# A change to a kernel

A Trainium2 kernel in Tile. Each change is traced through the code before it is run; then its result is given, and at the end why.

## The inputs

From the reference program:

~~~python
D_MODEL = 1024
BATCH = 1
SEQ = 1024
DEPTH = 2
GDN_HEADS = 4
GDN_DK = 128
GDN_DV = 128
CONV_WIDTH = 4
GDN_CHUNK = 64
ATT_HEADS = 4
ATT_DH = 128
IDX_HEADS = 4
IDX_DH = 64
TOPK_MAX = 256
Q_BLOCK = 128
GLA_HEADS = 4
GLA_DK = D_MODEL // 2 // GLA_HEADS
GLA_DV = D_MODEL // GLA_HEADS
GLA_RANK = 16
GLA_TAU = 16.0
GLA_CHUNK = 64
N_GROUPS = 4
EXPERTS_PER_GROUP = 8
N_EXPERTS = N_GROUPS * EXPERTS_PER_GROUP
TOP_K_EXPERTS = 2
D_EXPERT = 512
MOE_BLOCK = 128
ROPE_THETA = 10000.0
EPS = 1e-6
GDN_QK = GDN_HEADS * GDN_DK
GDN_V = GDN_HEADS * GDN_DV
ATT_W = ATT_HEADS * ATT_DH
EVEN_SPLITS = [GDN_QK, GDN_QK, GDN_V, GDN_V, GDN_HEADS, GDN_HEADS,
               ATT_W, ATT_W, ATT_W, IDX_HEADS * IDX_DH, IDX_DH, IDX_HEADS]
EVEN_IN = int(sum(EVEN_SPLITS))
EVEN_MIX = GDN_V + ATT_W
ODD_SPLITS = [GLA_HEADS * GLA_DK, GLA_HEADS * GLA_DK, GLA_HEADS * GLA_DV,
              GLA_HEADS * GLA_DV, GLA_RANK]
ODD_IN = int(sum(ODD_SPLITS))
ODD_MIX = GLA_HEADS * GLA_DV
~~~

The reference program's inputs, by name, type and shape:

~~~text
x: float32 [1, 1024, 1024]
c: float32 [1, 1024]
positions: int32 [1, 1024]
ada_w: float32 [2, 1024, 6144]
ada_b: float32 [2, 6144]
norm_mix: float32 [2, 1024]
norm_ffn: float32 [2, 1024]
even_w_in: float32 [1, 1024, 3916]
gdn_conv_w: float32 [1, 4, 1536]
gdn_a_log: float32 [1, 4]
gdn_dt_bias: float32 [1, 4]
gdn_out_norm: float32 [1, 128]
even_w_out: float32 [1, 1024, 1024]
gla_w_in: float32 [1, 1024, 3088]
gla_w_gate2: float32 [1, 16, 512]
gla_b_gate2: float32 [1, 512]
gla_out_norm: float32 [1, 256]
gla_w_out: float32 [1, 1024, 1024]
router_group_w: float32 [2, 1024, 4]
router_group_b: float32 [2, 4]
router_exp_w: float32 [2, 4, 1024, 8]
router_exp_b: float32 [2, 4, 8]
exp_w1: float32 [2, 32, 1024, 512]
exp_w3: float32 [2, 32, 1024, 512]
exp_w2: float32 [2, 32, 512, 1024]
final_norm: float32 [1024]
~~~

## The kernel

This version passes the check below. Parts that the changes do not touch are left out, as marked.

~~~python
import math
from contextlib import ExitStack
import numpy as np
import concourse.bass as bass
import concourse.tile as tile
from concourse import mybir
F32 = mybir.dt.float32
F32R = mybir.dt.float32r
BF = mybir.dt.bfloat16
I32 = mybir.dt.int32
I16 = mybir.dt.int16
U8 = mybir.dt.uint8
AF = mybir.ActivationFunctionType
OP = mybir.AluOpType
AX = mybir.AxisListType
PSUM = bass.MemoryType.PSUM
DRAM = bass.MemoryType.DRAM
P = 128
T = 1024
NT = T // P
D = 1024
KD = D // P
NE = 32
NX = 15
EPS = 1e-6
NEG = -1e30
F4 = [P, 4, P]
def bcast(ap, n):
    return bass.AP(tensor=ap.tensor, offset=ap.offset, ap=[[0, n]] + [list(x) for x in ap.ap])
def merge(gens):
    gens = list(gens)
    while gens:
        gens = [g for g in gens if next(g, g) is not g]
        yield
def chain(gens):
    for g in gens:
        yield from g
def take_turns(gens):
    gens = list(gens)
    while gens:
        g = gens.pop(0)
        if next(g, g) is not g:
            gens.append(g)
            yield
def run(gen):
    for _ in gen:
        pass
def as4(p):
    return p.rearrange("p (h t) -> p h t", h=4)
def col4(x):
    return x[:, :, None].to_broadcast(F4)
class Trunk:
    def __init__(self, tc, ctx, d, out):
        self.tc, self.nc, self.ctx, self.d, self.out = tc, tc.nc, ctx, d, out
        self.cp = ctx.enter_context(tc.tile_pool(name="const", bufs=1))
        self.dram = ctx.enter_context(tc.tile_pool(name="scratch", bufs=1, space=DRAM))
        v = tc.nc.vector
        self.tt, self.ts, self.stt, self.red = v.tensor_tensor, v.tensor_scalar, v.scalar_tensor_tensor, v.tensor_reduce
        self.act, self.mm, self.tr = tc.nc.scalar.activation, tc.nc.tensor.matmul, tc.nc.tensor.transpose
    def pool(self, st, name, bufs=1, **kw):
        return st.enter_context(self.tc.tile_pool(name=name, bufs=bufs, reuse_waits="tile", **kw))
    def psum(self, st, name):
        return self.pool(st, name, space=PSUM)
    def state(self):
        self.x1 = self.dram.tile([T, D], F32, name="x1")
        self.hbuf = self.dram.tile([T, D], F32, name="hbuf")
        self.ybuf = self.dram.tile([2 * T, D], F32, name="ybuf")
        self.x2 = self.dram.tile([T, D], F32, name="x2")
        self.obuf = self.dram.tile([T, D], F32, name="obuf")
    def mm3(self, ps, a, b, first, last):
        (ah, al), (bh, bl) = a, b
        self.mm(ps, ah, bh, start=first, stop=False)
        self.mm(ps, ah, bl, start=False, stop=False)
        self.mm(ps, al, bh, start=False, stop=last)
    def rsqrt(self, pool, out, ss, scale, eps, name):
        n = ss.shape[-1]
        y = pool.tile([P, n], F32, name=name + "y", bufs=2)
        t = pool.tile([P, n], F32, name=name + "t", bufs=2)
# ... lines 79 to 81 left out
        for _ in range(3):
            if n == 1:
                self.stt(t, out, y, out, op0=OP.mult, op1=OP.mult)
            else:
                self.tt(t, out, out, op=OP.mult)
                self.tt(t, t, y, op=OP.mult)
            self.ts(t, t, -0.5, 1.5, op0=OP.mult, op1=OP.add)
            self.tt(out, out, t, op=OP.mult)
    def four(self, p, lhs, rhs):
        for h in range(4):
            self.mm(p[:, h * P:(h + 1) * P], lhs[:, h], rhs[:, h], start=True, stop=True)
    def flip4(self, p, x):
        for h in range(4):
            self.tr(p[:, h * P:(h + 1) * P], x[:, h], self.ident)
    def constants(self):
        nc, cp, ts, tt = self.nc, self.cp, self.ts, self.tt
        with self.tc.tile_pool(name="cinit", bufs=1) as p:
            jp = p.tile([P, P], I32, name="jp")
            nc.gpsimd.iota(jp, pattern=[[1, P]], base=0, channel_multiplier=-1)
            row = p.tile([P, P], I32, name="row")
            col = p.tile([P, P], I32, name="col")
            nc.gpsimd.iota(row, pattern=[[0, P]], base=0, channel_multiplier=1)
            nc.gpsimd.iota(col, pattern=[[1, P]], base=0, channel_multiplier=0)
            self.ident, self.tri, self.low, self.upp = (cp.tile([P, P], F32, name=n) for n in ("ident", "tri", "low", "upp"))
            for t, op in ((self.ident, OP.is_equal), (self.tri, OP.is_ge), (self.low, OP.is_lt), (self.upp, OP.is_gt)):
                ts(t, jp, 0.0, None, op0=op)
            self.ones = cp.tile([P, P], F32, name="ones")
            nc.vector.memset(self.ones, 1.0)
            xr = p.tile([P, P], I32, name="xr")
            tt(xr, row, col, op=OP.bitwise_xor)
            xf = p.tile([P, P], F32, name="xf")
            nc.vector.tensor_copy(xf, xr)
            self.mU = cp.tile([P, 7, P], U8, name="mU")
            t = p.tile([P, P], F32, name="t")
# ... lines 116 to 122 left out
            ii = p.tile([P, 1], I32, name="ii")
            ts(ii, row[:, :1], 7, None, op0=OP.bitwise_and)
            iif = p.tile([P, 1], F32, name="iif")
            nc.vector.tensor_copy(iif, ii)
            ci = p.tile([P, 8], F32, name="ci")
# ... lines 128 to 130 left out
            self.io128 = cp.tile([P, P], BF, name="io128")
            nc.vector.tensor_copy(self.io128, col)
            self.io8, self.io8m, self.pcol = (cp.tile([P, n], F32, name=x) for n, x in ((8, "io8"), (8, "io8m"), (1, "pcol")))
# ... lines 134 to 136 left out
    def rope_tables(self, cp):
        nc, ts, stt = self.nc, self.ts, self.stt
        inv = (np.float32(1.0) / np.power(np.float32(10000.0), np.arange(0, 128, 2, dtype=np.float32) / np.float32(128))).astype(np.float32)
        self.cos = cp.tile([P, NT, 64], F32, name="cos")
        self.sin = cp.tile([P, NT, 64], F32, name="sin")
        with self.tc.tile_pool(name="rinit", bufs=1) as p:
            pos = p.tile([P, NT], I32, name="pos")
            nc.scalar.dma_start(pos, self.d["positions"].rearrange("b (i p) -> p (b i)", p=P))
            posf = p.tile([P, NT], F32, name="posf")
            nc.vector.tensor_copy(posf, pos)
            iv = p.tile([P, 64], F32, name="iv")
            for j in range(64):
                nc.gpsimd.memset(iv[:, j:j + 1], float(inv[j]))
            ang = p.tile([P, NT, 64], F32, name="ang")
# ... lines 151 to 155 left out
            for dst, sh, add in ((self.sin, 0.0, 0.0), (self.cos, 0.25, math.pi / 2)):
                n = p.tile([P, NT * 64], F32, name="n")
                r = p.tile([P, NT * 64], F32, name="r")
# ... lines 159 to 163 left out
                stt(r, n, -c3, r, op0=OP.mult, op1=OP.add)
                ts(r, r, add, 3.1415925, op0=OP.add, op1=OP.min)
                ts(r, r, -3.1415925, None, op0=OP.max)
                self.act(dst.rearrange("p a b -> p (a b)"), r, AF.Sin)
    def cond_setup(self):
        nc, cp = self.nc, self.cp
        c = cp.tile([P, KD], F32, name="ccol")
        nc.scalar.dma_start(c, self.d["c"].rearrange("b (k p) -> p (b k)", p=P))
        s = cp.tile([P, KD], F32, name="csil")
        self.act(s, c, AF.Silu)
        nc.vector.tensor_copy(self.cond, s[:, :, None].to_broadcast([P, KD, 32]))
        self.COL = {}
        self.mods = self.dram.tile([2, 6 * D], F32, name="mods")
    def ada_steps(self, rounds, wp, pp, load, wait):
        nc, cp = self.nc, self.cp
        n, total = 0, 2 * KD * len(rounds)
        w = load(0)
        for layer, g in rounds:
            bias = wp.tile([P, 512], F32, name="adab", bufs=1)
# ... lines 183 to 185 left out
            ps = pp.tile([P, 512], F32, name="ada", bufs=1)
            for k in range(KD):
                for u in range(2):
                    n += 1
                    ahead = load(n) if n < total else None
                    for j in range(2):
                        q = 32 * (2 * u + j)
# ... lines 193 to 198 left out
            self.tt(mr, ps, bias, op=OP.add)
            for _ in range(wait):
                yield
            if g:
# ... lines 203 to 206 left out
            pt = pp.tile([P, 512], F32, name="ada", bufs=1)
            for c in range(4):
                self.tr(pt[:, c * P:(c + 1) * P], mr[:, c * P:(c + 1) * P], self.ident)
            col = cp.tile([P, 4, 4], F32, name=f"col{layer}{g}")
            nc.vector.tensor_copy(col, pt.rearrange("p (c j r) -> p j c r", c=4, j=4)[:, :, :, 0])
            self.COL[layer, g] = col
    def ada_tile(self, i, rounds):
        (layer, g), (k, u) = rounds[i // (2 * KD)], divmod(i % (2 * KD), 2)
        c0 = g * 2048 + u * 1024
        return self.d["ada_w"][layer, k * P:(k + 1) * P, c0:c0 + 1024]
    def mod_col(self, layer, v):
        g, j = divmod(2 * v, 4)
        return self.COL[layer, g][:, j:j + 2].rearrange("p j c -> p (j c)")
    def mod_row(self, layer, v):
        return bcast(self.mods[layer, v * D:(v + 1) * D], P)
    def normalise(self, sp, xs, junk):
        n = len(xs)
        ss = sp.tile([P, n], F32, name="nss", bufs=2)
        rs = sp.tile([P, n], F32, name="nrs", bufs=2)
        for j, x in enumerate(xs):
            self.act(junk, x, AF.Square, accum_out=ss[:, j:j + 1])
        self.rsqrt(sp, rs, ss, 1.0 / D, EPS, "nr")
        for j, x in enumerate(xs):
            self.ts(x, x, rs[:, j:j + 1], None, op0=OP.mult)
    def mixer_norm(self, layer, get, sp, pp, tag, hh, hl):
        nc, act = self.nc, self.act
        gcol = sp.tile([P, KD], F32, name="gcol")
        nc.scalar.dma_start(gcol, self.d["norm_mix"][layer].rearrange("(k p) -> p k", p=P))
        a = sp.tile([P, KD], F32, name="acol")
        sh, sc = self.mod_col(layer, 0), self.mod_col(layer, 1)
        self.stt(a, sc, 1.0, gcol, op0=OP.add, op1=OP.mult)
        for i0 in range(0, NT, 2):
            for n, y in enumerate(get(i0)):
                i = i0 + n
                hf = sp.tile([P, KD, P], F32, name="nhf", bufs=2)
                for u in range(2):
                    pt = pp.tile([P, 512], F32, name=tag, bufs=2)
# ... lines 244 to 246 left out
                    for c in range(4):
                        k = u * 4 + c
                        if c % 2:
                            act(hf[:, k], pt[:, c * P:(c + 1) * P], AF.Identity, scale=a[:, k:k + 1], bias=sh[:, k:k + 1])
                        else:
                            self.ts(hf[:, k], pt[:, c * P:(c + 1) * P], a[:, k:k + 1], sh[:, k:k + 1], op0=OP.mult, op1=OP.add)
                sl = slice(i * P, (i + 1) * P)
# ... lines 254 to 256 left out
    def load_group(self, wp, w, c0, cols, width):
        v = w.rearrange("(k p) n -> p k n", p=P)
        hi = wp.tile([P, KD, width], F32R, name="whi", bufs=2)
        lo = wp.tile([P, KD, width], F32R, name="wlo", bufs=2)
        for h in range(4):
            ks = slice(2 * h, 2 * h + 2)
            raw = wp.tile([P, 2, width], F32, name="wraw", bufs=3)
            self.nc.sync.dma_start(raw[:, :, :cols], v[:, ks, c0:c0 + cols])
            self.act(hi[:, ks, :cols], raw[:, :, :cols], AF.Copy)
            self.tt(lo[:, ks, :cols], raw[:, :, :cols], hi[:, ks, :cols].bitcast(F32), op=OP.subtract)
        return hi, lo
    def tok_proj(self, pp, hT, w, i, cols):
        (hh, hl), (hi, lo) = hT, w
        ps = pp.tile([P, 512], F32, name="pj", bufs=3)
        sl = slice(i * P, (i + 1) * P)
        for k in range(KD):
            self.mm3(ps[:, :cols], (hh[:, k, sl], hl[:, k, sl]), (hi[:, k, :cols], lo[:, k, :cols]), k == 0, k == KD - 1)
        return ps
    def chan_proj(self, pp, hT, w, c, u):
        (hh, hl), (hi, lo) = hT, w
        ps = pp.tile([P, 512], F32, name="pj", bufs=3)
        sl, cc = slice(u * 512, (u + 1) * 512), slice(c * P, (c + 1) * P)
        for k in range(KD):
            self.mm3(ps, (hi[:, k, cc], lo[:, k, cc]), (hh[:, k, sl], hl[:, k, sl]), k == 0, k == KD - 1)
        return ps
    def load_cols(self, r, pp, tag, rows, n, dst):
        self.nc.scalar.dma_start(r, rows)
        pt = pp.tile([P, 512], F32, name=tag, bufs=2)
        self.tr(pt[:, :n], r, self.ident[:n, :n])
        self.nc.vector.tensor_copy(dst, pt[:, :n])
    def even_keep(self, st):
        nc = self.nc
        kp = self.pool(st, "keep0")
        self.cond = kp.tile([P, KD, 32], F32, name="cond")
        self.blk = kp.tile([P, 16], F32, name="blk")
        self.in8 = kp.tile([P, 8], F32, name="in8")
        self.at8 = kp.tile([P, 8], U8, name="at8")
        self.same8 = kp.tile([P, P], F32, name="same8")
        self.ab = kp.tile([P, NT, 8], F32, name="ab")
        self.gdec = {n: kp.tile([P, NT, 4], F32, name="g" + n) for n in ("g", "beta", "nbeta")}
        self.gexp = kp.tile([P, 3, NT, 4], F32, name="gexp")
        self.nm = {}
        for i in range(NT):
            S = (i + 1) * P
            self.nm[i] = kp.tile([P, S], BF, name=f"nm{i}")
# ... lines 302 to 305 left out
    def even_inproj(self):
# ... lines 307 to 309 left out
        self.qkvT = self.dram.tile([12, P, T], F32, name="qkvT")
        self.zs = self.dram.tile([T, 512], F32, name="zs")
        self.vb = self.dram.tile([T, 512], F32, name="vb")
        self.qbT = self.dram.tile([4, P, T], F32, name="qbT")
        self.kbT = self.dram.tile([4, P, T], F32, name="kbT")
        W = 324
# ... lines 316 to 320 left out
        pp = self.psum(s3, "psA")
        hT = hh, hl = hp.tile([P, KD, T], F32R, name="hh"), hp.tile([P, KD, T], F32R, name="hl")
# ... lines 323 to 325 left out
        for i in range(NT):
            x = xp.tile([P, D], F32, name=f"x{i}")
            nc.sync.dma_start(x, d["x"][0, i * P:(i + 1) * P, :])
            xs.append(x)
        junk = xp.tile([P, D], BF, name="junk")
        wide = {}
        def first(i):
            k, u = divmod(i, 2)
            if u == 0:
                wide[k] = wp.tile([P, KD * W], F32, name="aw", tag="wlo" if k % 2 else "whi", bufs=2)[:, :2048]
                nc.sync.dma_start(wide[k], d["ada_w"][0, k * P:(k + 1) * P, :2048])
            return wide[k][:, u * 1024:(u + 1) * 1024]
# ... lines 338 to 345 left out
        def later(i):
            x = ap_.tile([P, 1024], F32, name="adaw", bufs=2)
            nc.gpsimd.dma_start(x, self.ada_tile(i, rounds))
            return x
        ada = self.ada_steps(rounds, ap_, pp, later, 2)
        ip = self.pool(s2, "idx")
        iq = hp.tile([P, 3, T], F32, name="iT")
        wi = hp.tile([P, NT, 4], F32, name="wi")
        def rope(mk, x, o, i, H, E, step):
            cs = self.cos[:, i, None, None, ::step].to_broadcast([P, H, 2, E])
            sn = self.sin[:, i, None, None, ::step].to_broadcast([P, H, 2, E])
            b = mk([P, H, 2, E], "rb")
            tt(o, x, cs, op=OP.mult)
            tt(b, x, sn, op=OP.mult)
            tt(o[:, :, 0], o[:, :, 0], b[:, :, 1], op=OP.subtract)
            tt(o[:, :, 1], o[:, :, 1], b[:, :, 0], op=OP.add)
        def im(shape, name):
            return ip.tile(shape, F32, name=name, tag="im", bufs=3)
        for i in range(NT):
# ... lines 365 to 371 left out
            pt = pp.tile([P, 512], F32, name="tp", bufs=2)
# ... lines 373 to 380 left out
        def m2(shape, name):
            return sp.tile(shape, F32, name=name, tag="m2", bufs=4)
        def m4(shape, name):
            return sp.tile(shape, F32, name=name, tag="m4", bufs=3)
        def score(i):
            S = (i + 1) * P
            sc = m4([P, S], "sc")
            n = 1 if S <= 512 else 2
            for u in range(n):
                c = slice(u * S // n, (u + 1) * S // n)
                for h in range(4):
                    b = 64 * (h % 2)
                    ps = pp.tile([P, 512], F32, name="sc", bufs=2)
# ... lines 394 to 404 left out
        cw = sp.tile([P, 48], F32, name="cw")
# ... lines 406 to 429 left out
        for _ in self.select_keys(ep, score):
            next(cv)
        sel = self.select(ep)
        for n, _ in enumerate(cv):
# ... lines 434 to 449 left out
        def turn(a, dst, i):
            pt = pp.tile([P, 512], F32, name="tp", bufs=2)
            af = a.rearrange("p h u e -> p (h u e)")
            for c in range(2):
                self.tr(pt[:, c * P:(c + 1) * P], af[:, c * P:(c + 1) * P], self.ident)
            o = m2([P, 2, P], "qo")
            act(o, pt[:, :256].rearrange("p (c t) -> p c t", c=2), AF.Copy)
            nc.scalar.dma_start(dst[:, :, i * P:(i + 1) * P].rearrange("c p t -> p c t"), o)
# ... lines 458 to 477 left out
        def values():
            for u in range(2):
                wg = self.load_group(wp, w, 3080 + u * 256, 256, W)
                for i in range(NT):
                    ps = self.tok_proj(pj, hT, wg, i, 256)
                    o = wp.tile([P, 256], F32, name="vo", tag="wraw", bufs=3)
                    act(o, ps[:, :256], AF.Copy)
                    nc.scalar.dma_start(self.vb[i * P:(i + 1) * P, u * 256:u * 256 + 256], o)
                    yield
        return values(), st
    def select_keys(self, sp, score):
        ts = self.ts
        self.shi, self.slo = {}, {}
        for i in range(2, NT):
            S = (i + 1) * P
            self.shi[i] = sp.tile([P, S], I16, name=f"hi{i}")
            self.slo[i] = sp.tile([P, S], I16, name=f"lo{i}")
            u = score(i).bitcast(I32)
            t1, key = (sp.tile([P, T], I32, name=n, tag="t4", bufs=2)[:, :S] for n in ("skt", "skk"))
# ... lines 497 to 503 left out
    def select(self, sp):
        nc, tt, ts, stt = self.nc, self.tt, self.ts, self.stt
        hi, lo = self.shi, self.slo
        def t4(S, name, dt=F32):
            return sp.tile([P, T], dt, name=name, tag="t4", bufs=2)[:, :S]
        def t2(S, name, dt=BF):
            return sp.tile([P, T], dt, name=name, tag="t2", bufs=2)[:, :S]
        def search(eng, ids):
            n = len(ids)
            tgt, cnt, cand, ge, ph, pl, need, up = (sp.tile([P, n], F32, name=x + eng)
                                                    for x in ("tgt", "cnt", "cand", "ge", "ph", "pl", "need", "up"))
            def count(src, j, c):
                S = src.shape[-1]
                jk = sp.tile([P, T], U8, name="jk" + eng)
                if eng == "v":
                    ts(jk[:, :S], src, c[:, j:j + 1], 0.0, op0=OP.is_ge, op1=OP.add, accum_out=cnt[:, j:j + 1])
                else:
                    self.act(jk[:, :S], src, AF.Sign, bias=c[:, j:j + 1], accum_out=cnt[:, j:j + 1])
            def above(dst, p, step):
                if eng == "v":
                    o = ts(dst, p, step, None, op0=OP.add)
                else:
                    o = ts(dst, p, -1.0, 0.5 - step, op0=OP.mult, op1=OP.add)
                self.tc.keep_in_program_order(o)
            def bits(src, p):
                nc.vector.memset(p, -32768.0)
                for b in range(15, -1, -1):
                    bit = float(1 << b)
                    above(cand, p, bit)
                    for j, i in enumerate(ids):
                        count(src[i], j, cand)
                    tt(ge, cnt, tgt, op=OP.is_ge)
                    stt(p, ge, bit, p, op0=OP.mult, op1=OP.add)
                    yield
# ... lines 538 to 545 left out
            else:
                for j, i in enumerate(ids):
                    S = (i + 1) * P
                    ts(tgt[:, j:j + 1], cnt[:, j:j + 1], -1.0, 512.0 - 2 * S, op0=OP.mult, op1=OP.add)
            for j, i in enumerate(ids):
                S = (i + 1) * P
# ... lines 552 to 557 left out
            for j, i in enumerate(ids):
                S = (i + 1) * P
# ... lines 560 to 572 left out
    def decay(self, sp, pp):
        nc, d, tt, ts, act = self.nc, self.d, self.tt, self.ts, self.act
        al, db = (sp.tile([P, 4], F32, name=n) for n in ("al", "db"))
# ... lines 576 to 579 left out
        y, e, u, r = (sp.tile(sm, F32, name="s" + n) for n in ("y", "e", "u", "r"))
# ... lines 581 to 601 left out
        ps = pp.tile([P, 512], F32, name="tp", bufs=2)
# ... lines 603 to 605 left out
    def even_mix(self, values, held):
# ... lines 607 to 609 left out
        with ExitStack() as st:
            dp = self.pool(st, "gdn")
            pg = self.psum(st, "psG")
            pre = {}
            def prep(i):
                def g_ps():
                    return pg.tile([P, 512], F32, name=f"g{i % 2}", bufs=2)
                def t4(name):
                    return dp.tile(F4, F32, name=name, bufs=2)
                qkv = dp.tile([P, 12, P], F32, name="qkv", bufs=2)
                nc.sync.dma_start(qkv, self.qkvT[:, :, i * P:(i + 1) * P].rearrange("c p t -> p c t"))
                ss = dp.tile([P, 8], F32, name="ss", bufs=2)
                rr = dp.tile([P, 8], F32, name="rr", bufs=2)
# ... lines 623 to 637 left out
                G = t4("Y")
# ... lines 639 to 646 left out
                DM = t4("DM")
# ... lines 648 to 650 left out
                DB = t4("DB")
                nc.gpsimd.tensor_tensor(DB, DM, col4(nbeta[:, i]), op=OP.mult)
                yield
                kqT = dp.tile([P, 4, 2, P], F32, name="kqT", bufs=2)
# ... lines 655 to 660 left out
                N, A = t4("N"), t4("A")
# ... lines 662 to 670 left out
                M = t4("Y")
                nc.gpsimd.tensor_tensor(M.rearrange("p h (b c) -> p h b c", c=8), N.rearrange("p h (b c) -> p h b c", c=8),
                                        self.blk[:, None, :, None].to_broadcast(b8), op=OP.mult)
                C = dp.tile([P, 4, 8], F32, name="C", bufs=2)
# ... lines 675 to 677 left out
                R = dp.tile([P, 4, 8, 8], F32, name="R8", bufs=2)
# ... lines 679 to 683 left out
                W8 = dp.tile([P, 4, 8, 8], F32, name="W8", bufs=2)
                act(W8, p[:, :256].rearrange("p (h c k) -> p h c k", h=4, c=8), AF.Copy)
                X = dp.tile([P, 4, 8], F32, name="X8", bufs=2)
                u = dp.tile([P, 4, 8], F32, name="u8", bufs=2)
# ... lines 688 to 696 left out
                for l in range(3, 7):
# ... lines 698 to 703 left out
                    Y = t4("Y")
# ... lines 705 to 710 left out
                pre[i] = v, kn, kqT, A, V
            run(merge([values, prep(0), prep(1)]))
            held.close()
            self.stream_pools(0)
            gp = self.pool(st, "att")
            kv = self.pool(st, "kv")
            pp = self.psum(st, "psB")
            kbT = kv.tile([P, 4, T], F32, name="kbT")
            vb = kv.tile([P, NT, 512], F32, name="vb")
            gn = kv.tile([P, P], F32, name="gn")
            nc.scalar.dma_start(gn, bcast(d["gdn_out_norm"][0], P))
            S = kv.tile(F4, F32, name="S")
            nc.gpsimd.memset(S, 0.0)
            def step(i, oc):
                def s_ps():
                    return pp.tile([P, 512], F32, name="st", bufs=1)
                def t4(name):
                    return gp.tile(F4, F32, name=name)
                v, kd, kqT, A, V = pre.pop(i)
                p1 = s_ps()
                self.four(p1, kqT[:, :, 0], S)
                r = t4("r")
                tt(r, as4(p1), col4(E[:, 0, i]), op=OP.mult)
                tt(r, v, r, op=OP.subtract)
                yield
                p2 = s_ps()
                self.four(p2, kqT[:, :, 1], S)
                o = t4("o")
                tt(o, as4(p2), col4(E[:, 0, i]), op=OP.mult)
                yield
                p3 = s_ps()
                self.four(p3, V, r)
                vn = t4("vn")
                tt(vn, as4(p3), col4(beta[:, i]), op=OP.mult)
                yield
                p5 = s_ps()
                self.four(p5, kd, vn)
                tt(S, S, col4(E[:, 2, i]), op=OP.mult)
                tt(S, S, as4(p5), op=OP.add)
                yield
                p4 = s_ps()
                self.four(p4, A, vn)
                tt(o, o, as4(p4), op=OP.add)
                z = t4("z")
                nc.sync.dma_start(z.rearrange("p h t -> p (h t)"), self.zs[i * P:(i + 1) * P, :])
                nc.gpsimd.tensor_tensor(z, z, gn[:, None, :].to_broadcast(F4), op=OP.mult)
                yield
                tt(r, o, o, op=OP.mult)
                ss = gp.tile([P, 4], F32, name="oss")
                rr = gp.tile([P, 4], F32, name="orr")
                self.red(ss, r, axis=AX.X, op=OP.add)
                self.rsqrt(gp, rr, ss, 1.0 / P, EPS, "go")
                tt(o, o, col4(rr), op=OP.mult)
                tt(as4(oc[:, :512]), o, z, op=OP.mult)
                yield
            def head(i, h, oc, qT, ta, tb):
                n = (i + 1) * P
                scale = P ** -0.5
                nch = 1 if n <= 512 else 2
                w = n // nch
                L = gp.tile([P, T], F32, name="L", bufs=2)
                mx = gp.tile([P, 4], F32, name="mx", bufs=2)
                for c in range(nch):
                    p = ta[0].tile([P, 512], F32, name=ta[1], bufs=ta[2])
                    mm(p[:, :w], qT[:, h], kbT[:, h, c * w:(c + 1) * w], start=True, stop=True)
                    nc.vector.tensor_tensor_reduce(L[:, c * w:(c + 1) * w], p[:, :w], self.nm[i][:, c * w:(c + 1) * w], 1.0,
                                                   -3e38, op0=OP.add, op1=OP.max, accum_out=mx[:, c:c + 1])
                    yield
                if nch == 2:
                    tt(mx[:, 0:1], mx[:, 0:1], mx[:, 1:2], op=OP.max)
                ts(mx[:, 2:3], mx[:, 0:1], -scale, None, op0=OP.mult)
                act(L[:, :n], L[:, :n], AF.Exp, scale=scale, bias=mx[:, 2:3], accum_out=mx[:, 3:4])
                yield
                PT = gp.tile([P, NT, P], F32, name="PT", bufs=2)
                for j0 in range(0, i + 1, 4):
                    jn = min(4, i + 1 - j0)
                    p = tb[0].tile([P, 512], F32, name=tb[1], bufs=tb[2])
                    for j in range(jn):
                        tr(p[:, j * P:(j + 1) * P], L[:, (j0 + j) * P:(j0 + j + 1) * P], self.ident)
                    act(PT[:, j0:j0 + jn], p[:, :jn * P].rearrange("p (j t) -> p j t", j=jn), AF.Copy)
                    yield
                po = ta[0].tile([P, 512], F32, name=ta[1], bufs=ta[2])
                for j in range(i + 1):
                    mm(po[:, :P], PT[:, j], vb[:, j, h * P:(h + 1) * P], start=(j == 0), stop=(j == i))
                nc.vector.reciprocal(mx[:, 3:4], mx[:, 3:4])
                ts(oc[:, 512 + h * P:512 + (h + 1) * P], po[:, :P], mx[:, 3:4], None, op0=OP.mult)
                yield
            def attend(i, oc, ta, tb):
                sl = slice(i * P, (i + 1) * P)
                nc.sync.dma_start(kbT[:, :, sl], self.kbT[:, :, sl].rearrange("h p t -> p h t"))
                nc.sync.dma_start(vb[:, i], self.vb[sl, :])
                qT = gp.tile(F4, F32, name="qT", bufs=2)
                nc.sync.dma_start(qT, self.qbT[:, :, sl].rearrange("h p t -> p h t"))
                for h in range(4):
                    yield from head(i, h, oc, qT, ta, tb)
            def pair_out(a):
                oc = [gp.tile([P, D], F32, name="oc", bufs=2) for _ in range(2)]
                for n in range(2):
                    yield from step(a + n, oc[n])
                for n in range(2):
                    yield from attend(a + n, oc[n], (pp, "at", 2), (pp, "tp", 1))
                    nc.sync.dma_start(self.obuf[(a + n) * P:(a + n + 1) * P, :], oc[n])
            for a in range(0, NT - 2, 2):
                if a == 4:
                    self.wout = self.load_out(d["even_w_out"][0])
                run(merge([pair_out(a), take_turns([prep(a + 2), prep(a + 3)])]))
            a = NT - 2
            oc = [gp.tile([P, D], F32, name="oc", bufs=2) for _ in range(2)]
            run(merge([chain([step(a, oc[0]), step(a + 1, oc[1])]),
                       attend(a, oc[0], (pp, "at", 2), (pp, "tp", 1)), attend(a + 1, oc[1], (pg, "g0", 2), (pg, "g1", 2))]))
            for n in range(2):
                nc.sync.dma_start(self.obuf[(a + n) * P:(a + n + 1) * P, :], oc[n])
    def stream_pools(self, layer):
        self.rst = ExitStack()
        kp = self.kp = self.pool(self.rst, f"kp{layer}", side="right")
        self.wst = ExitStack()
        self.rawp = self.pool(self.wst, f"raw{layer}", side="right")
        self.wts = kp.tile([P, NT, 2], F32, name="wts")
        self.R = kp.tile([P, NT, NE], F32, name="R")
        self.AUX = kp.tile([P, NT, NE, 3], BF, name="AUX")
        self.base = kp.tile([P, NT + 1, NE], F32, name="base")
    def raw(self):
        return self.rawp.tile([P, 2048], F32, name="raw", bufs=5)
    def load_out(self, w_out):
        v = w_out.rearrange("(k p) n -> p k n", p=P)
        raw = []
        for c in range(KD // 2):
            r = self.raw()
            self.nc.sync.dma_start(r.rearrange("p (k n) -> p k n", k=2), v[:, 2 * c:2 * c + 2])
            raw.append(r)
        return raw
    def tail_setup(self, layer, st, raw, xin):
        nc, d = self.nc, self.d
        wp = self.pool(st, "wout")
        self.tp = sp = self.pool(st, "tail")
        self.layer, self.xin = layer, xin
        self.wh = wp.tile([P, KD, D], F32R, name="woh")
        self.wl = wp.tile([P, KD, D], F32R, name="wol")
# ... lines 849 to 852 left out
        self.gt, self.a, self.sh = (wp.tile([P, D], F32, name=n) for n in ("gtm", "af", "shf"))
# ... lines 854 to 856 left out
        g = sp.tile([P, D], F32, name="tx", bufs=2)
        nc.scalar.dma_start(g, bcast(d["norm_ffn"][layer], P))
        self.stt(self.a, self.a, 1.0, g, op0=OP.add, op1=OP.mult)
        self.wr = wp.tile([P, KD, 96], F32, name="wr")
# ... lines 861 to 864 left out
        self.rbias = wp.tile([P, 36], F32, name="rbias")
# ... lines 866 to 868 left out
        tok = wp.tile([P, NT, 2], I32, name="tok")
# ... lines 870 to 872 left out
        self.tlo = wp.tile([P, NT], F32, name="tlo")
# ... lines 874 to 876 left out
        self.lgb = wp.tile([P, NT, 36], F32, name="lgb")
    def tail_in(self, pp, i, oc):
        sp = self.tp
        x = sp.tile([P, D], F32, name="tx", bufs=2)
        self.nc.sync.dma_start(x, self.xin[i * P:(i + 1) * P, :])
        oh = sp.tile([P, KD, P], F32R, name="oh", bufs=2)
        ol = sp.tile([P, KD, P], F32R, name="ol", bufs=2)
        for u in range(2):
            p = pp.tile([P, 512], F32, name="tp", bufs=2)
            us = slice(u * 4, u * 4 + 4)
            for c in range(4):
                self.tr(p[:, c * P:(c + 1) * P], oc[:, (u * 4 + c) * P:(u * 4 + c + 1) * P], self.ident)
            self.act(oh[:, us], as4(p), AF.Copy)
            self.tt(ol[:, us], as4(p), oh[:, us].bitcast(F32), op=OP.subtract)
        return x, oh, ol
    def tail_project(self, pp, i, x, oh, ol):
        nc, sp, tt = self.nc, self.tp, self.tt
        m = sp.tile([P, D], F32, name="tm")
        for u in range(2):
            us = slice(u * 512, (u + 1) * 512)
            p = pp.tile([P, 512], F32, name="op", bufs=2)
# ... lines 898 to 901 left out
        tt(x, x, m, op=OP.add)
        nc.sync.dma_start(self.x1[i * P:(i + 1) * P, :], x)
        ss = sp.tile([P, 1], F32, name="tss")
        rs = sp.tile([P, 1], F32, name="trs")
        self.act(m, x, AF.Square, accum_out=ss)
        self.rsqrt(sp, rs, ss, 1.0 / D, EPS, "tr")
        h = sp.tile([P, KD, P], F32, name="th", bufs=2)
        self.stt(m, x, rs, self.a, op0=OP.mult, op1=OP.mult)
        tt(h.rearrange("p k q -> p q k"), m.rearrange("p (q k) -> p q k", k=KD),
           self.sh.rearrange("p (q k) -> p q k", k=KD), op=OP.add)
        nc.sync.dma_start(self.hbuf[i * P:(i + 1) * P, :], h.rearrange("p k q -> p (k q)"))
        self.th = h
        yield
    def tail_route(self, pp, i, h):
        sp = self.tp
        hT = sp.tile([P, KD, P], F32, name="thT")
        for u in range(2):
            p = pp.tile([P, 512], F32, name="tq", bufs=1)
# ... lines 920 to 922 left out
        p = pp.tile([P, 512], F32, name="tq", bufs=1)
# ... lines 924 to 928 left out
    def route(self, pp, i0, n):
        nc, tt, ts, stt, red, act = self.nc, self.tt, self.ts, self.stt, self.red, self.act
        rp = self.tp
        ii = slice(i0, i0 + n)
        lg = self.lgb[:, ii]
        def t(shape, name):
            return rp.tile([P, n] + shape, F32, name=name)
        def first_max(x, w, name):
            m, ix = t([], name + "m"), t([], name + "i")
            e, oh = t([w], name + "t"), t([w], name + "o")
            red(m, x, axis=AX.X, op=OP.max)
            tt(e, x, m[:, :, None].to_broadcast([P, n, w]), op=OP.is_equal)
            tt(e, e, self.io8m[:, None, :w].to_broadcast([P, n, w]), op=OP.mult)
            red(ix, e, axis=AX.X, op=OP.min)
            ts(ix, ix, 99.0, None, op0=OP.add)
            tt(oh, self.io8[:, None, :w].to_broadcast([P, n, w]), ix[:, :, None].to_broadcast([P, n, w]), op=OP.is_equal)
            return m, oh
        G = lg[:, :, 0:4]
# ... lines 947 to 962 left out
        ps = pp.tile([P, 512], F32, name="tq", bufs=1)
# ... lines 964 to 988 left out
    def tail(self, pp, get):
        def first(i):
            yield from get(i)
            self.cur = self.tail_in(pp, i, self.oc)
        run(first(0))
        late = None
        for i in range(NT):
            cur = self.cur
            run(merge([self.tail_project(pp, i, *cur)] + ([first(i + 1)] if i + 1 < NT else [])))
            if late is not None:
                self.tail_route(pp, i - 1, late)
            late = self.th
        self.tail_route(pp, NT - 1, late)
    def moe(self, layer):
        nc, tc, d = self.nc, self.tc, self.d
        tt, ts, stt, act, mm, tr = self.tt, self.ts, self.stt, self.act, self.mm, self.tr
        with ExitStack() as st:
# ... lines 1006 to 1009 left out
            gt = kp.tile([P, D], F32, name="gtf")
            nc.scalar.dma_start(gt, self.mod_row(layer, 5))
            xgs = [kp.tile([P, D], F32, name=f"xg{n}") for n in range(2)]
# ... lines 1013 to 1016 left out
            yix, tix = (kp.tile([P, NE], I32, name=n) for n in ("yix", "tix"))
            def split(raw):
                out = []
                for u in range(2):
                    us = slice(u * 1024, (u + 1) * 1024)
                    h = wp.tile([P, 1024], F32R, name="mhi", bufs=9)
                    l = wp.tile([P, 1024], F32R, name="mlo", bufs=9)
                    act(h, raw[:, us], AF.Copy)
                    tt(l, raw[:, us], h.bitcast(F32), op=OP.subtract)
                    out.append((h, l))
                return out
            def weights(e, n):
                out = []
                r0 = (layer * NE + e) * P
                for u in range(2):
                    r = self.raw()
                    nc.sync.dma_start(r, rows[n][r0:r0 + P, u * 2048:(u + 1) * 2048])
                    out += split(r)
                return out
            def places(R, aux, iy, it):
                p = pp.tile([P, 512], F32, name="ix", bufs=1)
                for i in range(NT):
                    m = sp.tile([P, P], BF, name="oneh", bufs=6)
                    ts(m, self.io128, R(i), None, op0=OP.is_equal)
                    mm(p[:, :3], m, aux(i), start=(i == 0), stop=(i == NT - 1))
                c = sp.tile([P, 4], F32, name="pc", bufs=2)
                nc.vector.tensor_copy(c[:, :3], p[:, :3])
                stt(c[:, 0:1], c[:, 0:1], 32.0, c[:, 1:2], op0=OP.mult, op1=OP.add)
                ts(c[:, 2:3], c[:, 2:3], -2.0 ** 21, 2.0 ** 21, op0=OP.mult, op1=OP.add)
                tt(iy, c[:, 0:1], c[:, 2:3], op=OP.add)
                ts(it, iy, 1, None, op0=OP.logical_shift_right)
            def gather(it, xg):
                nc.gpsimd.indirect_dma_start(out=xg, out_offset=None, in_=self.hbuf,
                                             in_offset=bass.IndirectOffsetOnAxis(ap=it, axis=0),
                                             bounds_check=T - 1, oob_is_err=False)
            def tokens(xg):
                xh = sp.tile([P, KD, P], F32R, name="xh", bufs=2)
                xl = sp.tile([P, KD, P], F32R, name="xl", bufs=2)
                for u in range(2):
                    p = pp.tile([P, 512], F32, name="tp", bufs=2)
                    for c in range(4):
                        k = u * 4 + c
                        tr(p[:, c * P:(c + 1) * P], xg[:, k * P:(k + 1) * P], self.ident)
                    us = slice(u * 4, u * 4 + 4)
                    act(xh[:, us], as4(p), AF.Copy)
                    tt(xl[:, us], as4(p), xh[:, us].bitcast(F32), op=OP.subtract)
                return xh, xl
            def up(x, w):
                xh, xl = x
                p = pp.tile([P, 512], F32, name="h", bufs=3)
                for k in range(KD):
                    ks = slice((k % 2) * 512, (k % 2 + 1) * 512)
                    hi, lo = w[k // 2]
                    self.mm3(p, (xh[:, k], xl[:, k]), (hi[:, ks], lo[:, ks]), k == 0, k == KD - 1)
                return p
            def gated(p1, p3):
                s = sp.tile([P, 512], F32, name="s1", bufs=2)
                act(s, p1, AF.Silu)
                hd = sp.tile(F4, F32, name="hd", bufs=2)
                v = "p (q k) -> p q k"
                tt(hd.rearrange("p k q -> p q k"), s.rearrange(v, k=4), p3.rearrange(v, k=4), op=OP.mult)
                return hd
            def hidden(hd):
                p = pp.tile([P, 512], F32, name="tp", bufs=2)
                self.flip4(p, hd)
                hh = sp.tile(F4, F32R, name="hh", bufs=2)
                hl = sp.tile(F4, F32R, name="hl", bufs=2)
                act(hh, as4(p), AF.Copy)
                tt(hl, as4(p), hh.bitcast(F32), op=OP.subtract)
                return hh, hl
            def down(h, w, iy):
                hh, hl = h
                y = sp.tile([P, D], F32, name="y", bufs=2)
                for u in range(2):
                    us = slice(u * 512, (u + 1) * 512)
                    p = pp.tile([P, 512], F32, name="y", bufs=2)
                    for k in range(4):
                        hi, lo = w[k]
                        self.mm3(p, (hh[:, k], hl[:, k]), (hi[:, us], lo[:, us]), k == 0, k == 3)
                    tt(y[:, us], p, gt[:, us], op=OP.mult)
                return nc.gpsimd.indirect_dma_start(out=self.ybuf, out_offset=bass.IndirectOffsetOnAxis(ap=iy, axis=0),
                                                    in_=y, in_offset=None, bounds_check=2 * T - 1, oob_is_err=False)
            def at(e):
                places(lambda i: self.R[:, i, e:e + 1], lambda i: self.AUX[:, i, e], yix[:, e:e + 1], tix[:, e:e + 1])
                gather(tix[:, e:e + 1], xgs[e % 2])
# ... lines 1102 to 1123 left out
            b = kp.tile([P, 1], F32, name="blk")
            nc.vector.memset(b, 0.0)
            with tc.For_i(0, nv, 1) as _:
                def f(shape, name, dt=F32):
                    return sp.tile(shape, dt, name=name)
# ... lines 1129 to 1141 left out
                def loop_weights(n):
                    out = []
                    for u in range(2):
                        r = self.raw()
                        nc.gpsimd.indirect_dma_start(out=r, out_offset=None, in_=half[n],
                                                     in_offset=bass.IndirectOffsetOnAxis(ap=wrow[:, u:u + 1], axis=0))
                        out += split(r)
                    return out
# ... lines 1150 to 1173 left out
    def overflow(self, kp, sp):
        nc, tt, ts = self.nc, self.tt, self.ts
        xb, xc = (kp.tile([P, NE], F32, name=n) for n in ("xb", "xc"))
        self.ioe = kp.tile([P, NE], F32, name="ioe")
        nc.vector.tensor_copy(self.ioe, self.io128[:, :NE])
        xi = kp.tile([P, NE], I32, name="xi")
        n = kp.tile([P, 1], I32, name="nx")
# ... lines 1181 to 1188 left out
    def combine(self, sp, i):
        yt = sp.tile([P, 2, D], F32, name="yt", bufs=2)
        self.nc.sync.dma_start(yt, self.ybuf[i * 2 * P:(i + 1) * 2 * P, :].rearrange("(p k) d -> p k d", k=2))
        x = sp.tile([P, D], F32, name="xr", bufs=3)
        self.nc.sync.dma_start(x, self.x1[i * P:(i + 1) * P, :])
        self.stt(x, yt[:, 0], self.wts[:, i, 0:1], x, op0=OP.mult, op1=OP.add)
        self.stt(x, yt[:, 1], self.wts[:, i, 1:2], x, op0=OP.mult, op1=OP.add)
        return x
    def odd_inproj(self):
# ... lines 1198 to 1200 left out
        self.gv = self.dram.tile([T, D], F32, name="gv")
        self.gr = self.dram.tile([T, D], F32, name="gr")
        gq, gk = (self.dram.tile([4, P, T], F32, name=n) for n in ("gq", "gk"))
        self.gatt, self.gqe, self.gkd = (self.dram.tile([NT, P, 512], F32, name=n) for n in ("gatt", "gqe", "gkd"))
        self.geb = self.cp.tile([P, NT, 4], F32, name="geb")
        W = 260
        C = 1.0 / 16.0
        with ExitStack() as st:
# ... lines 1209 to 1211 left out
            hT = hh, hl = hp.tile([P, KD, T], F32R, name="hh"), hp.tile([P, KD, T], F32R, name="hl")
            bT = hp.tile([P, 4, T], F32, name="bT")
            glr = hp.tile([P, NT, 16], F32, name="glr")
            def post_r(sp, u, i, ps):
                n = 260 if u < 3 else 244
                z = sp.tile([P, 260], F32, name="z", bufs=2)
                act(z[:, :n], ps[:, :n], AF.Silu)
                nc.scalar.dma_start(self.gr[i * P:(i + 1) * P, u * 260:u * 260 + n], z[:, :n])
            s2 = ExitStack()
            xp = self.pool(s2, "x1p")
            junk = xp.tile([P, D], BF, name="junk")
            def get(i):
                xs = []
                for j in range(i, i + 2):
                    x = self.combine(xp, j)
                    nc.sync.dma_start(self.x2[j * P:(j + 1) * P, :], x)
                    xs.append(x)
                self.normalise(xp, xs, junk)
                return xs
# ... lines 1231 to 1242 left out
            gl = sp.tile([16, T], F32, name="gl")
            for u in range(2):
                p = pp.tile([P, 512], F32, name="tp", bufs=2)
# ... lines 1246 to 1248 left out
            w2 = sp.tile([16, 512], F32, name="w2")
            nc.scalar.dma_start(w2, d["gla_w_gate2"][0])
            bc = sp.tile([P, 4], F32, name="bc")
            self.load_cols(sp.tile([4, P], F32, name="lcr"), pp, "tp", d["gla_b_gate2"][0].rearrange("(c p) -> c p", p=P), 4, bc)
            one = sp.tile([P, T], BF, name="restart")
            nc.gpsimd.memset(one, 1.0)
            nc.gpsimd.memset(one.rearrange("p (i t) -> p i t", i=NT)[:, :, 0], 0.0)
            def decay():
                for c in range(4):
                    y = sp.tile([P, T], F32, name="ly", bufs=2)
                    e = sp.tile([P, T], F32, name="le", bufs=2)
                    for u in range(2):
                        p = pp.tile([P, 512], F32, name="tp", bufs=2)
# ... lines 1262 to 1269 left out
            def qk():
                for dst, c0, scale in ((gq, 0, P ** -0.5), (gk, 512, 1.0)):
                    for g in range(2):
                        wg = self.load_group(wp, w, c0 + g * 256, 256, W)
                        for c in range(2):
                            xc = sp.tile([P, T], F32, name="xc", bufs=2)
                            for u in range(2):
                                ps = self.chan_proj(pp, hT, wg, c, u)
                                act(xc[:, u * 512:(u + 1) * 512], ps, AF.Copy, scale=scale)
                                yield
                            nc.sync.dma_start(dst[g * 2 + c], xc)
            run(merge([qk(), decay()]))
            def vr():
                for u in range(4):
                    wg = self.load_group(wp, w, 1024 + u * 256, 256, W)
                    for i in range(NT):
                        ps = self.tok_proj(pp, hT, wg, i, 256)
                        o = sp.tile([P, 256], F32, name="vo", bufs=2)
# ... lines 1288 to 1295 left out
            def intra(i):
                sl = slice(i * P, (i + 1) * P)
                def t4(name, bufs=2):
                    return sp.tile(F4, F32, name=name, bufs=bufs)
                def a_ps():
                    return pp.tile([P, 512], F32, name="a", bufs=3)
# ... lines 1302 to 1310 left out
                for l in range(7):
                    s = 1 << l
                    n = 4 * 64 // s
                    def halves(x):
                        x = x.rearrange("p h (m u s) -> p (h m) u s", u=2, s=s)
                        return x[:, :, 0], x[:, :, 1]
                    E, F = t4("E"), t4("F")
# ... lines 1318 to 1345 left out
            def intras():
                for i in range(0, NT, 2):
                    yield from merge([intra(i), intra(i + 1)])
            run(merge([vr(), intras()]))
    def odd_mix(self):
        nc, d = self.nc, self.d
        tt, stt, act, mm = self.tt, self.stt, self.act, self.mm
        with ExitStack() as st:
# ... lines 1354 to 1356 left out
            gn = kp.tile([P, 256], F32, name="gn")
            nc.scalar.dma_start(gn, bcast(d["gla_out_norm"][0], P))
            S = kp.tile([P, 4, 256], F32, name="S")
# ... lines 1360 to 1362 left out
            def out(i):
                at, eq, kd = (gp.tile(F4, F32, name=n, bufs=2) for n in ("at", "eq", "kd"))
                for x, src in ((at, self.gatt), (eq, self.gqe), (kd, self.gkd)):
                    nc.sync.dma_start(x.rearrange("p h t -> p (h t)"), src[i])
                v = gp.tile(h4, F32, name="v", bufs=2)
                z = gp.tile(h4, F32, name="z")
# ... lines 1369 to 1372 left out
                ss = gp.tile([P, 4], F32, name="ss", bufs=2)
                rr = gp.tile([P, 4], F32, name="rr", bufs=2)
                oc = gp.tile([P, D], F32, name="oc", bufs=2)
                po = []
                for u in range(2):
                    p = pp.tile([P, 512], F32, name="o", bufs=2)
# ... lines 1379 to 1385 left out
                for u in range(2):
                    p = pp.tile([P, 512], F32, name="s", bufs=1)
# ... lines 1388 to 1400 left out
    def even_tail(self):
        nc = self.nc
        with ExitStack() as st:
            pp = self.psum(st, "psC")
            self.tail_setup(0, st, self.wout, self.d["x"][0])
            def out(i):
                oc = self.tp.tile([P, D], F32, name="oc", bufs=2)
                nc.sync.dma_start(oc, self.obuf[i * P:(i + 1) * P, :])
                self.oc = oc
                yield
            self.tail(pp, out)
_INS = ["x", "c", "positions", "ada_w", "ada_b", "norm_mix", "norm_ffn", "even_w_in", "gdn_conv_w", "gdn_a_log", "gdn_dt_bias",
        "gdn_out_norm", "even_w_out", "gla_w_in", "gla_w_gate2", "gla_b_gate2", "gla_out_norm", "gla_w_out", "router_group_w",
        "router_group_b", "router_exp_w", "router_exp_b", "exp_w1", "exp_w3", "exp_w2", "final_norm"]
def layer0_mixer(k):
    with ExitStack() as st:
        k.even_keep(st)
        k.cond_setup()
        k.constants()
        k.even_mix(*k.even_inproj())
    k.even_tail()
def final(k):
    with ExitStack() as st:
        fp = k.pool(st, "fin")
        fn = fp.tile([P, D], F32, name="fng")
        k.nc.scalar.dma_start(fn, bcast(k.d["final_norm"], P))
        for i in range(NT):
            x = k.combine(fp, i)
            ss = fp.tile([P, 1], F32, name="fss", bufs=2)
            rs = fp.tile([P, 1], F32, name="frs", bufs=2)
            o = fp.tile([P, D], F32, name="fo", bufs=2)
# ... lines 1432 to 1436 left out
def trunk_kernel(tc, d, out):
    with ExitStack() as ctx:
        k = Trunk(tc, ctx, d, out)
        k.state()
        layer0_mixer(k)
        k.moe(0)
        k.odd_inproj()
        k.stream_pools(1)
        k.odd_mix()
        k.moe(1)
        final(k)
def kernel(**inputs):
# ... lines 1449 to 1452 left out
    for name in _INS:
        a = np.ascontiguousarray(inputs[name])
        arrays[f"in_{name}_dram"] = a
        d[name] = nc.dram_tensor(f"in_{name}_dram", a.shape, mybir.dt.from_np(a.dtype), kind="ExternalInput").ap()
    out = nc.dram_tensor("out_0_dram", (1, T, D), F32, kind="ExternalOutput").ap()
# ... lines 1458 to 1462 left out
~~~

## The check

Each version is built for the chip and then run in the instruction-level simulator with its race detector on. The run must end, and the outputs must be finite and agree with the reference within bounds. A version can fail by a data race, a semaphore race, a deadlock, NaN or inf, wrong values, a read of memory that it has not written, or a refusal by the build. The simulator fills memory that was never written with NaN and refuses most reads of bytes that still belong to an earlier tile. Tile gives a tile its slot at its first write; tiles of one tag take their slots in the order in which the code first writes them, while other ready work may be reordered; a deadlock over slots is found when the kernel is built. The race detector takes semaphore waits and drains, with what follows from them, as order. Queue order serves between TensorE's matmuls and transposes, except in the row-tile case below; on another engine it does not order a compute instruction's write after an earlier compute instruction's read, whatever the distance. It also counts as data races, when nothing orders them, two engines on one PSUM bank and 32-partition quadrant, reads included; two matmuls from different row tiles of one tiling mode into one bank and quadrant; and two Pool instructions in which different Q7 cores both read or both write the same 16 partitions, the cores being counted from each operand's start partition. A wait on an engine's compute instruction covers its earlier compute instructions. Most reads of SBUF or PSUM bytes last written under another tensor's name are refused, padding included.

## Change 1, to the kernel above

~~~diff
--- before.py
+++ after.py
@@ -35,13 +35,16 @@
 def chain(gens):
     for g in gens:
         yield from g
-def take_turns(gens):
-    gens = list(gens)
+def take_turns(gens, n=2):
+    wait = list(gens)
+    gens = [wait.pop(0) for _ in range(min(n, len(wait)))]
     while gens:
         g = gens.pop(0)
         if next(g, g) is not g:
             gens.append(g)
             yield
+        elif wait:
+            gens.insert(0, wait.pop(0))
 def run(gen):
     for _ in gen:
         pass
@@ -795,31 +798,26 @@
                 nc.vector.reciprocal(mx[:, 3:4], mx[:, 3:4])
                 ts(oc[:, 512 + h * P:512 + (h + 1) * P], po[:, :P], mx[:, 3:4], None, op0=OP.mult)
                 yield
-            def attend(i, oc, ta, tb):
+            def heads(i, oc, ta, tb):
                 sl = slice(i * P, (i + 1) * P)
                 nc.sync.dma_start(kbT[:, :, sl], self.kbT[:, :, sl].rearrange("h p t -> p h t"))
                 nc.sync.dma_start(vb[:, i], self.vb[sl, :])
                 qT = gp.tile(F4, F32, name="qT", bufs=2)
                 nc.sync.dma_start(qT, self.qbT[:, :, sl].rearrange("h p t -> p h t"))
-                for h in range(4):
-                    yield from head(i, h, oc, qT, ta, tb)
-            def pair_out(a):
-                oc = [gp.tile([P, D], F32, name="oc", bufs=2) for _ in range(2)]
-                for n in range(2):
-                    yield from step(a + n, oc[n])
-                for n in range(2):
-                    yield from attend(a + n, oc[n], (pp, "at", 2), (pp, "tp", 1))
-                    nc.sync.dma_start(self.obuf[(a + n) * P:(a + n + 1) * P, :], oc[n])
-            for a in range(0, NT - 2, 2):
+                return [head(i, h, oc, qT, ta, tb) for h in range(4)]
+            A0, A1 = ((pp, "at", 2), (pp, "tp", 1)), ((pg, "g0", 2), (pg, "g1", 2))
+            for a in range(0, NT, 2):
                 if a == 4:
                     self.wout = self.load_out(d["even_w_out"][0])
-                run(merge([pair_out(a), take_turns([prep(a + 2), prep(a + 3)])]))
-            a = NT - 2
-            oc = [gp.tile([P, D], F32, name="oc", bufs=2) for _ in range(2)]
-            run(merge([chain([step(a, oc[0]), step(a + 1, oc[1])]),
-                       attend(a, oc[0], (pp, "at", 2), (pp, "tp", 1)), attend(a + 1, oc[1], (pg, "g0", 2), (pg, "g1", 2))]))
-            for n in range(2):
-                nc.sync.dma_start(self.obuf[(a + n) * P:(a + n + 1) * P, :], oc[n])
+                oc = [gp.tile([P, D], F32, name="oc", bufs=2) for _ in range(2)]
+                steps = chain([step(a, oc[0]), step(a + 1, oc[1])])
+                if a + 2 < NT:
+                    run(merge([steps, take_turns(heads(a, oc[0], *A0) + heads(a + 1, oc[1], *A0)),
+                               take_turns([prep(a + 2), prep(a + 3)])]))
+                else:
+                    run(merge([steps, chain(heads(a, oc[0], *A0)), chain(heads(a + 1, oc[1], *A1))]))
+                for n in range(2):
+                    nc.sync.dma_start(self.obuf[(a + n) * P:(a + n + 1) * P, :], oc[n])
     def stream_pools(self, layer):
         self.rst = ExitStack()
         kp = self.kp = self.pool(self.rst, f"kp{layer}", side="right")
~~~

### Trace

1. The hunks in order.
 - `take_turns(gens, n=2)`: keeps at most `n` generators active; when one ends, the next waiting one goes to the front. Host-side order only.
 - `attend` becomes `heads`: a plain function that issues the `kbT`, `vb` and `qT` loads on call and returns four `head` generators. Tags `qT` (2), and through `head` `L`, `mx`, `PT` (2 each), PSUM `at` (2), `tp` (1).
 - `pair_out` goes; the loop is `range(0, NT, 2)`, with `oc` (2), `steps`, heads and preps merged. `A0`, `A1` name the PSUM tags.
 - The last pair is folded into the loop; the `obuf` stores of both tiles follow each `run`.

2. `take_turns` by hand, 8 heads. `gens=[h0,h1]`, `wait` holds 6. h0 is popped, advanced and appended, then h1, alternating. When h0 ends, `elif wait: gens.insert(0, wait.pop(0))` gives `[h2,h1]`, and the loop advances h2 without a yield between. When the list empties with nothing waiting, it stops. With two preps, `wait` is empty and the behaviour is the former one. Could a generator be lost? One that ends with `wait` non-empty always brings in another, so all 8 run.

3. Can a third head need a slot of a tag with two before the first has given its slot up? Yields per head: `nch` + 1 + ceil((i+1)/4) + 1. For i=0..3: 1+1+1+1 = 4. For i=4,5 (n=640, 768): 2+1+2+1 = 6. For i=6,7 also 6. Both tiles of a pair therefore have equal lengths, and heads end in the order they start. h2 writes its `L` only after h0 has returned, so h0's last `L` read (the transposes), last `mx` read (the scale of `po`) and last `PT` read (the `po` matmuls) are all traced before. In the pair a=4, the four heads of tile 4 and the four of tile 5 follow one another with the same counts. The slot wait points backwards; no cycle arises from `L`, `mx` or `PT`.

4. PSUM tags shared by two interleaved heads. `tp` has one slot: `p = tb[0].tile(...)`, the transposes and the `act(PT[:, j0:j0 + jn], ...)` that empties it all lie between two yields. Each `at` tile is filled by `mm` and emptied by `tensor_tensor_reduce` before the yield; `po` is filled and read by `ts(oc[...])` in one piece. No PSUM tile is open across a yield, so the other head never stands between a fill and its evacuation. The accumulation `start=(j == 0), stop=(j == i)` also runs unbroken in trace order, in its own tile, hence its own bank; the Trainium skill's PSUM page on two groups sharing one bank does not come into play.
 Banks: `st` 1 + `at` 2 + `tp` 1 = 4 in `pp`; `g0` 2 + `g1` 2 = 4 in `pg`. No tag is added on the printed lines.

5. Steps against preps, since `dp` holds `kqT` and others twice. prep(a+2) needs the slot of tile a, which step(a) still reads. Does the merge now advance the steps later relative to the preps? Formerly each round advanced `pair_out` by one piece (step first) and one prep piece. Now each round advances `steps`, one head piece, one prep piece. `chain` uses `yield from`, as did `pair_out`, so step(a) takes rounds 1 to 6 and step(a+1) rounds 7 to 12 in both versions. The trace order of step pieces relative to prep pieces is identical; only head pieces come between. Parts of `prep` are left out, but this comparison does not need them.

6. Could heads in between block a step? Step's inputs are `pre`, `S`, `E`, `beta`, `z`, `gn`; its PSUM is `st`, which heads do not use. Its only meeting point with heads is `oc`: step writes `oc[:, :512]`, heads write `oc[:, 512 + h * P:...]`, disjoint columns. First write of `oc[0]` is by h0's fourth or sixth piece or by step's sixth; `oc[1]` comes later. Two slots hold both. The next pair's `oc` waits for the two `obuf` DMAs of this pair, traced right after `run`. Those wait for heads and steps of pair a, which wait on nothing of pair a+2. The chain from step(a+2) to the store of pair a therefore runs only backwards.

7. Loads pulled to the front. `heads(a, ...)` and `heads(a + 1, ...)` are both evaluated before the run, so for a=0 `kbT` columns 0-127 and 128-255 are loaded before any head. Head of i=0 reads `kbT[:, h, 0:128]` and `vb[:, 0]`; head of i=1 reads 256 columns and `vb[:, 0..1]`. Is any column read before a load names it? For i=5, columns 0-767 were loaded at a=0, 2, 4. At a=6, 768-1023 complete it. Loads into later columns do not touch columns being read. `qT` takes two slots per pair; the pair a+2 writes come after all heads of pair a are traced, so their release exists. The source `self.vb` is written by `values`, exhausted in the earlier `run(merge([values, ...]))`.

8. Does DMA order need anything? The Trainium skill's DMA page says that two DMAs through the same engine are not ordered, and only the completion semaphore orders them. Here every load-to-matmul and `oc`-to-`obuf` edge is between accesses to named tiles, from which Tile makes the waits. No manual semaphore is added or removed.

9. The loop's ends. `a == 4` is reached once, so `self.wout` gets its four `raw` tiles out of five slots once, as before. At a=6, `a + 2 < NT` is 8 < 8, false: the branch uses `A0` for tile 6 and `A1` for tile 7, with `chain(heads(...))` giving one head per tile at once, two in all, matching `L`'s two slots. `g0` and `g1` are idle by then, since the preps 6 and 7 ended in the a=4 run. `pre.pop(6)` and `pre.pop(7)` find entries set there. Stores of all eight row blocks occur.

10. Names and arguments. `heads(a, oc[0], *A0)` binds `ta=(pp,"at",2)`, `tb=(pp,"tp",1)`; `head(i, h, oc, qT, ta, tb)` matches its signature. List concatenation of two lists of four gives eight. `step` and `head` take `i` as an argument, so the loop variable is not captured late. No operand or instruction form is new, and no buffer grows.

11. Weighing: no fault has been found. The riskiest access is the third head's first write of `L` while its neighbour still runs; it closes on `elif wait: gens.insert(0, wait.pop(0))`, which starts it only after an earlier head has ended. A deadlock through unseen lines of `prep` is the main remainder, made small by the unchanged step/prep interleave. The forecast is that the version will pass.

Verdict before the run: it passes the check (chance of passing: 90 in 100).

### Result

The version passed the check.

## Why change 1 passed

A near version deadlocked:

~~~text
DeadlockException: Deadlock detected!
Tile raw_9741 (needed by I-9742, InstDMACopy from kernel.py::1031) is waiting for a slot of tag 'raw' (without tag= or offset=, a tile's tag is its name) of pool 'raw0' (bufs=5); all of that tag's slots are held by raw_7180, raw_7182, raw_7184, raw_7186, raw_9731.
Tile L_7983 (needed by I-7987, InstCustomDveAnt from kernel.py::779) is waiting for a slot of tag 'L' (without tag= or offset=, a tile's tag is its name) of pool 'att' (bufs=2); all of that tag's slots are held by L_7966, L_7971.
[cut]
~~~

From that version to this one:

~~~diff
--- before.py
+++ after.py
@@ -816,5 +816,5 @@
                                take_turns([prep(a + 2), prep(a + 3)])]))
                 else:
-                    run(merge([steps, take_turns(heads(a, oc[0], *A0)), take_turns(heads(a + 1, oc[1], *A1))]))
+                    run(merge([steps, chain(heads(a, oc[0], *A0)), chain(heads(a + 1, oc[1], *A1))]))
                 for n in range(2):
                     nc.sync.dma_start(self.obuf[(a + n) * P:(a + n + 1) * P, :], oc[n])
~~~

The easiest place to break is the slot count of tag `L`: `L = gp.tile([P, T], F32, name="L", bufs=2)`. A head keeps its `L` from its first logits until the transposes that fill `PT`, several yields later, so at most two heads may hold an `L` at once.

In the pairs before the last, `take_turns` with `n=2` draws from one list of eight heads, and `elif wait: gens.insert(0, wait.pop(0))` admits a third only after one has ended. In the last pair two streams run side by side. `chain(heads(a, oc[0], *A0))` and `chain(heads(a + 1, oc[1], *A1))` open one head each, two in all.

The near version used `take_turns` on both streams there: two heads of each tile, four in all. The code then first writes a third and a fourth `L` before the last reads of the first two. The message shows it: `L_7983` waits while `L_7966` and `L_7971` hold both slots. `raw_9741` is likely a consequence, since four of its holders fit the tiles that `load_out` keeps. The rest of the cycle is cut from the message.

The deciding rule, a slot at first write in code order for each tag, comes from the check's text, and the message names the tag. The build found the deadlock, so no program reached a chip. The passing version on a chip: not run.

The trace in hindsight. The forecast was right. Steps 3 and 9 decided it: step 3 shows that a third head starts only after one has ended, and step 9 counts "one head per tile at once, two in all, matching `L`'s two slots", the very count that the near version breaks.

Recounted: 4 pieces per head for tiles 0 to 3, 6 for tiles 4 to 7, eight PSUM banks, four of five `raw` slots. 

Step 5 leaned on the partly left-out `prep`, but only through the unchanged order of step and prep pieces. The pass settles step 11's doubt about a cycle there for the build and the simulator.

To carry over. When generators are interleaved more deeply, count for each branch how many can be open at once across all merged streams, and compare that with the `bufs` of every tag they hold across a yield.
